# A change to a kernel

A Trainium2 kernel in raw Bass. Each change is traced through the code before it is run; then its result is given, and at the end why.

## The inputs

From the reference program:

~~~python
D_MODEL = 2048
BATCH = 1
SEQ = 256
DEPTH = 1
CONV_WIDTH = D_MODEL // 2
CONV_K = 3
HEAD_DIM = 128
ATTN_WIDTH = D_MODEL // 2
N_HEADS = ATTN_WIDTH // HEAD_DIM
D_FF = 4 * D_MODEL
BLOCK_Q = 128
EPS = 1e-6
SPLIT_SIZES = (CONV_WIDTH, CONV_WIDTH, CONV_WIDTH,
               ATTN_WIDTH, ATTN_WIDTH, ATTN_WIDTH,
               N_HEADS, D_MODEL, D_MODEL)
IN_COLS = sum(SPLIT_SIZES)
SPLIT_POINTS = tuple(int(v) for v in np.cumsum(SPLIT_SIZES)[:-1])
ATTN_WIDTH_2 = D_MODEL // 2
ATTN_HEAD_DIM = 128
N_ATTN_HEADS = ATTN_WIDTH_2 // ATTN_HEAD_DIM
SSM_WIDTH = D_MODEL - ATTN_WIDTH_2
SSM_HEAD_DIM = 64
N_SSM_HEADS = SSM_WIDTH // SSM_HEAD_DIM
N_SSM_GROUPS = 2
SSM_HEADS_PER_GROUP = N_SSM_HEADS // N_SSM_GROUPS
D_STATE = 128
SSM_CONV = 4
SSM_CHUNK = 256
SSM_CONV_CH = SSM_WIDTH + 2 * N_SSM_GROUPS * D_STATE
MOBA_BLOCK = 256
MOBA_TOPK = 3
MOBA_Q_CHUNK = 32
REL_BUCKETS = 32
REL_MAX_DIST = 128
FFN_DIM = 5632
FFN_CONV = 3
_drawn_inputs = setup_inputs
def setup_inputs(seed=0):
    out = dict(first_inputs(seed))
    for name, value in second_inputs(seed + 1).items():
        if name != "x":
            out[name + "_2"] = value
    return out
def setup_inputs(seed=0):
    import zlib
    import numpy as np
    out = dict(_drawn_inputs(seed))
    spreads = {}
    factors = {'g_mix': 2.786,
     'b_gate': 8.0,
     'g_mlp': 3.231,
     'g_final': 2.797,
     'b_ada_2': 3.964,
     'norm_mix_g_2': 3.108,
     'rel_bias_2': 3.818,
     'attn_norm_g_2': 5.19,
     'conv_ssm_b_2': 32.357,
     'd_skip_2': 196.433,
     'ssm_norm_g_2': 5.956,
     'norm_ffn_g_2': 3.938,
     'conv_ffn_b_2': 21.662}
    for name, (base, spread) in spreads.items():
        noise = np.random.default_rng([zlib.crc32(name.encode()), seed]).standard_normal(out[name].shape)
        drawn = base * np.exp(spread * noise) if base else spread * noise
        out[name] = __import__('jax').numpy.asarray(drawn.astype(out[name].dtype))
    for name, factor in factors.items():
        out[name] = (out[name] * factor).astype(out[name].dtype)
    return out
~~~

## The kernel

This version passes the check below. Parts that the changes do not touch are left out, as marked.

~~~python
from collections import namedtuple
from contextlib import ExitStack
import numpy as np
import concourse.bass as bass
from concourse import mybir
from concourse.alu_op_type import AluOpType as ALU
F32 = mybir.dt.float32
F32R = mybir.dt.float32r
ACT = mybir.ActivationFunctionType
AX_X = mybir.AxisListType.X
P = 128
T = 256
D = 2048
NC = D // P
# ... lines 15 to 33 left out
POOL_LOWS = 3
VEC_SIZES = [("g_mix", 16), ("g_mlp", 16), ("b_gate", 32), ("conv_w", 24), ("b_f", 8), ("g_final", 16),
# ... lines 36 to 46 left out
STREAM = [("gate", 16), ("conv_in", 16), ("conv_mul", 8), ("v", 8), ("qk", 16), ("gate2", 16), ("branch", 16), ("mix", 16),
          ("ff", FF_GROUPS * GROUP1), ("in2", 20), ("heads", 3 * N_HEADS), ("out2", 16),
          ("ffn", FFN_GROUPS * GROUP2)]
PAIR0, _n = {}, 0
for _name, _size in STREAM:
    PAIR0[_name] = _n
    _n += _size // 2
ADA0 = {"gate": 0, "conv_in": 10, "v": 26, "qk": 32, "mix": 48, "ff": 64}
# ... lines 55 to 57 left out
CHUNKS = {"h%d" % (_i + 1): NC * _i for _i in range(4)}
# ... lines 59 to 64 left out
def build(nc, t):
    with ExitStack() as ctx:
# ... lines 67 to 71 left out
        def sem(name):
            if name not in sems:
                sems[name] = ctx.enter_context(nc.semaphore(name.replace(".", "_")))
            return sems[name]
# ... lines 76 to 79 left out
        X = sb("X", [P, NC, T])
        H = sb("H", [P, NC, 2 * T], F32R)
# ... lines 82 to 116 left out
        def V(name, i=0, n=1):
            return vec[:, bass.ds(VEC_AT[name] + i, n)]
# ... lines 119 to 125 left out
        conv = [work(6), work(7)]
# ... lines 127 to 156 left out
        def xb(i, n=1):
            return flat(X[:, bass.ds(i, n), :])
# ... lines 159 to 161 left out
        def piece(sp, pair, s, tiles, tile_pair, first=False):
            if not first:
                sp.wait_ge(sem("w_split"), 4 * pair + s + 1)
            cols = tiles.shape[2]
            lo, up = (0, PIECE) if s % 2 == 0 else (PIECE, cols)
            if cols < 2 * PIECE:
                cut = (cols // P + 1) // 2 * P
                lo, up = (0, cut) if s % 2 == 0 else (cut, cols)
            src = tiles[bass.ds(2 * tile_pair + s // 2, 1), :, lo:up].rearrange("a p c -> (a p) c")
            sp.dma_start(w_raw[:, s, 0:up - lo], src).then_inc(sem("w_landed%d" % s), 16)
        def stream(sp, pair0, pairs, tiles, tile_pair0):
            with sp.Fori(0, pairs) as i:
                for s in range(4):
                    piece(sp, pair0 + i, s, tiles, tile_pair0 + i)
        def cast_high0(act, A, slot):
            act.wait_ge(sem("w_landed%d" % slot), 16)
            A(w_hi[:, slot, :], w_raw[:, slot, :], ACT.Copy).then_inc(sem("w_high"), 1)
        def load_c_row(engine, n):
            engine.dma_start(c_rows[n], bass.AP(t["c_row"].tensor, n * ADA_K, [[0, P], [1, ADA_K]]))\
                .then_inc(sem("c_landed"), 16)
        def ssm_y(dve, STT, j):
            dve.wait_ge(sem("ssm.out"), 2 * j + 2)
            STT(zb(2 * j), zb(2 * j), V("d_skip", j), bank[5][:, 0:256], ALU.mult, ALU.add)\
                .then_inc(sem("ssm.y"), 1)
# ... lines 186 to 195 stand in the diff
            load_c_row(sp, 0)
            sp.dma_start(wf_raw[:, :, :], t["w_f"]).then_inc(sem("wf_landed"), 16)
            sp.dma_start(con[:, :], t["consts"]).then_inc(sem("con_landed"), 16)
            sp.dma_start(wdt_raw[:, :, :], t["w_dt"]).then_inc(sem("wdt_landed"), 16)
            sp.dma_start(rel[0:REL_BUCKETS, :], t["rel_bias"]).then_inc(sem("con_landed"), 16)
            stream(sp, PAIR0["gate"] + 1, 7, t["w_gate"], 1)
            stream(sp, PAIR0["conv_in"], PAIR0["gate2"] - PAIR0["conv_in"], t["w_z"], 0)
            stream(sp, PAIR0["gate2"], 8, t["w_gate"], 8)
            stream(sp, PAIR0["branch"], 8, t["w_branch"], 0)
            stream(sp, PAIR0["mix"], 8, t["w_mix"], 0)
            sp.wait_ge(sem("branch.operand"), 8 + N_HEADS)
            sp.dma_start(relhot, t["rel_onehot"]).then_inc(sem("hot_landed"), 16)
            with sp.Fori(0, FF_GROUPS) as g:
                stream(sp, PAIR0["ff"] + 16 * g, 8, t["w_ff1"], 8 * g)
                stream(sp, PAIR0["ff"] + 16 * g + 8, 8, t["w_ff2"], 8 * g)
            stream(sp, PAIR0["in2"], PAIR0["out2"] - PAIR0["in2"], t["w_in2"], 0)
            stream(sp, PAIR0["out2"], 8, t["w_out2"], 0)
            with sp.Fori(0, FFN_GROUPS) as g:
                stream(sp, PAIR0["ffn"] + 19 * g, 11, t["w_up"], 11 * g)
                stream(sp, PAIR0["ffn"] + 19 * g + 11, 8, t["w_down"], 8 * g)
            for n, (m, size) in enumerate(OUT_PARTS):
                sp.wait_ge(sem("final.out"), n + 1)
                sp.dma_start(t["out"][:, m:m + size, :], Z[:, m:m + size, :]).then_inc(sem("out_stored"), 16)
            sp.wait_ge(sem("out_stored"), 16 * len(OUT_PARTS))
        @block.tensor
        def _(pe):
            def mm(out, lhsT, rhs, start, stop):
                return nc.tensor.matmul(out, lhsT, rhs, start=start, stop=stop, skip_group_check=True)
            def keep_warm(n):
                for _ in range(n):
                    mm(bank[5][:, :], wn[:, 0:P], wn[:, :], True, True)
            def unit(pair, par, buf, chunks, operand=None, operand_base=0, two_banks=False, between=None, fresh=False):
                cut = FIRST_CHUNKS if chunks == NC else (chunks + 1) // 2
                pe.wait_ge(sem("bank_read"), 2 * (pair - fresh) + par + 1)
                for h, (k0, n) in enumerate(((0, cut), (cut, chunks - cut))):
                    if h and between:
                        between()
                    pe.wait_ge(sem("w_split"), CREDIT + 4 * pair + 2 * par + h + 1)
                    dst = bank[2 * h + par] if two_banks else bank[par]
                    def high(c):
                        start = c == 0 and (h == 0 or two_banks)
                        return mm(dst[:, :], w_hi[:, 2 * par + h, c * P:(c + 1) * P], buf[:, k0 + c, :], start, False)
                    def low(c):
# ... lines 239 to 245 stand in the diff
                            end = low(c)
                        else:
                            low(c)
                            end = high(c)
                    end.then_inc(sem("piece_used"), 1)
            def pair_of_units(pair, *args, **kwargs):
                for par in range(2):
                    unit(pair, par, *args, **kwargs)
            def joined_unit(pair, buf, chunks):
                cut = FIRST_CHUNKS if chunks == NC else (chunks + 1) // 2
                pe.wait_ge(sem("bank_read"), 2 * pair + 2)
                for k in range(chunks):
                    h, c = (0, k) if k < cut else (1, k - cut)
                    if c == 0:
                        pe.wait_ge(sem("w_split"), CREDIT + 4 * pair + 2 + h + 1)
                    high, low = (w[:, 2 + h, c * P:(c + 1) * P] for w in (w_hi, w_lo))
# ... lines 262 to 266 left out
            def token_sums(squares, weight, first=False, done=False):
                for b in range(2):
                    last = mm(bank[4][:, b:b + 1], squares[:, b * P:(b + 1) * P], weight, first and b == 0, done)
                if done:
                    last.then_inc(sem("norm.summed"), 1)
            def spread(name):
                pe.wait_ge(sem("norm.inverse"), NTH[name])
                mm(spread_out, ones[:, :], R[:, :], True, True).then_inc(sem("norm.spread"), 1)
            def pair_high_first(pair, operand_base, pool_base):
                for par in range(2):
                    pe.wait_ge(sem("bank_read"), 2 * pair + par + 1)
                out = bank[2:4]
                for k in range(NC):
                    h, lhs = k // FIRST_CHUNKS, slice(k % FIRST_CHUNKS * P, (k % FIRST_CHUNKS + 1) * P)
                    if k % FIRST_CHUNKS == 0:
                        pe.wait_ge(sem("w_split"), CREDIT + 4 * pair + h + 3)
                    pe.wait_ge(sem("h_high"), operand_base + k + 1)
                    for par in range(2):
                        mm(out[par][:, 0:T], w_hi[:, 2 * par + h, lhs], H[:, k, 0:T], k == 0, False)
                        mm(out[par][:, T:2 * T], w_lo[:, 2 * par + h, lhs], H[:, k, 0:T], False, False)
                first = list(range(2 * POOL_LOWS))
# ... lines 288 to 294 stand in the diff
                        end = mm(out[par][:, T:2 * T], w_hi[:, 2 * par + h, lhs], H[:, k, T:2 * T], False, k == NC - 1)
                        if k == NC - 1:
                            end.then_inc(sem("piece_used"), 2 - par)
                        elif k == FIRST_CHUNKS - 1 and par == 0:
                            end.then_inc(sem("piece_used"), 1)
            def sum_squares(name):
                pe.wait_ge(sem("norm.squares"), NTH[name])
                if NTH[name] > 1 and name != "ng1":
                    pe.wait_ge(sem("norm.root"), NTH[name] - 1)
# ... lines 304 to 310 stand in the diff
            for b in range(2):
                last = mm(bank[6][:, b:b + 1], ss[:, b * P:(b + 1) * P], ones[:, 0:1], b == 0, True)
            last.then_inc(sem("n1.tok"), 1)
            with pe.Fori(2, 8) as i:
                pair_of_units(PAIR0["gate"] + i, H, NC)
            def narrow(w, rows, nth):
                pe.wait_ge(sem("wn_split"), nth)
                for k in range(NC):
                    last = mm(bank[5][0:rows, :], w[:, k, :], H[:, k, :], k == 0, k == NC - 1)
                last.then_inc(sem("soft.rows"), 1)
            def turn_narrow(heads, nth):
                pe.wait_ge(sem("soft.copied"), nth)
                pe.wait_ge(sem("sel_ready"), 2)
                sel = small[0:2 * heads, SEL_AT[heads]:SEL_AT[heads] + heads]
                for b in range(2):
                    out = bank[4][:, b * heads:(b + 1) * heads]
                    mm(out, narrow_rows[0:2 * heads, b * P:(b + 1) * P], sel, b == 0, False)
# ... lines 328 to 330 left out
            pair_of_units(PAIR0["conv_in"], H, NC)
            turn_narrow(8, 1)
            with pe.Fori(1, 8) as i:
                pair_of_units(PAIR0["conv_in"] + i, H, NC)
# ... lines 335 to 339 left out
            with pe.Fori(0, 8) as i:
                pair_of_units(PAIR0["conv_mul"] + i, H, NC)
            with pe.Fori(0, 7) as i:
                pair_of_units(PAIR0["qk"] + i, H, NC)
            def attention(name, tl, k_step, k0, v0, fill, out_sem, out0, ahead):
                def scores(h):
# ... lines 346 to 349 left out
                    q, k = tl.qs[h % 2], zb(k0 + k_step * h)
# ... lines 351 to 383 left out
            attention("at1", at1, 2, 17, 32, lambda h, par: unit(PAIR0["gate2"] + h, par, H, NC), "branch.operand", 8,
                      ahead=lambda: pair_of_units(PAIR0["qk"] + 7, H, NC))
            pair_of_units(PAIR0["branch"], B, NC, "branch.operand", two_banks=True)
            with pe.Fori(1, 8) as i:
                pair_of_units(PAIR0["branch"] + i, B, NC, two_banks=True)
            with pe.Fori(0, 8) as i:
                pair_of_units(PAIR0["mix"] + i, U, NC, "merged")
            unit(PAIR0["ff"], 0, H, NC, "h_ready", CHUNKS["h2"])
            sum_squares("n2")
            unit(PAIR0["ff"], 1, H, NC)
            def ff1(g, first=0):
                with pe.Fori(first, 8) as i:
                    pair_of_units(PAIR0["ff"] + 16 * g + i, H, NC)
            def ff2(g, pairs=8):
                with pe.Fori(0, pairs) as i:
                    pair_of_units(PAIR0["ff"] + 16 * g + 8 + i, U, NC, "ff.u_ready", 16 * g)
# ... lines 400 to 409 left out
            token_sums(ss, epsb[:, 0:1], first=True)
# ... lines 411 to 413 left out
            token_sums(conv[1], ones[:, 0:1], done=True)
# ... lines 415 to 441 left out
            pair_high_first(PAIR0["in2"], CHUNKS["h3"], 0)
            pair_of_units(PAIR0["in2"] + 1, H, NC, fresh=True)
            with pe.Fori(2, 6) as i:
                pair_of_units(PAIR0["in2"] + i, H, NC)
            narrow(wdt, 32, 2)
            pair_of_units(PAIR0["in2"] + 6, H, NC)
            turn_narrow(16, 2)
            pair_of_units(PAIR0["in2"] + 7, H, NC)
            pair_of_units(PAIR0["in2"] + 8, H, NC)
# ... lines 451 to 453 left out
            pair_of_units(PAIR0["in2"] + 9, H, NC)
# ... lines 455 to 496 left out
            def outputs(h):
# ... lines 498 to 501 left out
                elif h % 2 == 0:
# ... lines 503 to 508 left out
            def head_slot(i):
# ... lines 510 to 513 left out
                elif what == 0 and i:
                    between = lambda: turn(h - 1)
                unit(PAIR0["heads"] + i // 2, i % 2, H, NC, between=between)
# ... lines 517 to 527 left out
            def half_unit(pair, slot, half, first=0, end=FIRST_CHUNKS):
                if first == 0:
                    pe.wait_ge(sem("w_split"), CREDIT + 4 * pair + slot + 1)
                for c in range(first, end):
                    k = 8 * half + c
                    if slot == 0:
                        pe.wait_ge(sem("out2.operand"), k + 1)
# ... lines 535 to 553 left out
            token_sums(ss, ones[:, 0:1], first=True)
# ... lines 555 to 566 left out
            with pe.Fori(2, 7) as i:
                pair_of_units(PAIR0["out2"] + i, B, NC)
            def last_pair(name, pair, buf, chunks):
# ... lines 570 to 572 left out
                token_sums(ss, ones[:, 0:1], first=True)
# ... lines 574 to 608 left out
            def ffn_group(g, first=0, down_pairs=8):
                pair = PAIR0["ffn"] + 19 * g
                with pe.Fori(first, FFN_BLOCKS) as i:
                    pair_of_units(pair + i, H, NC)
                first_down(pair + FFN_BLOCKS, FFN_BLOCKS * g)
                with pe.Fori(1, down_pairs) as i:
                    pair_of_units(pair + FFN_BLOCKS + i, U, FFN_BLOCKS)
            pair_high_first(PAIR0["ffn"], CHUNKS["h4"], POOL_LOWS)
            pair_of_units(PAIR0["ffn"] + 1, H, NC, fresh=True)
# ... lines 618 to 624 left out
        def _(act):
# ... lines 626 to 633 left out
            def load_sigmoid():
                A(small[:, 16:17], V("g_mix"), ACT.Sigmoid)
# ... lines 636 to 639 left out
            def take_half(pair, par, scale=1.0, slot=None, other=False):
                used = 2 * par + 2 if slot is None else slot + 1
                act.wait_ge(sem("piece_used"), CREDIT + 4 * pair + used)
                src = bank[par + 2 * other if slot is None else slot]
                A(half[par], src[:, T:2 * T], ACT.Copy, scale=scale).then_inc(sem("halves"), 1)
            def root(name, count=D, eps=0):
                src = bank[bank_of_sum[name]] if name in bank_of_sum else bank[4]
                act.wait_ge(sem("norm.summed"), NTH[name])
                if NTH[name] > 1 and name != "ng1":
                    act.wait_ge(sem("norm.inverse"), NTH[name] - 1)
                out, sums = (token_root, bank[4][:, 0:2]) if name in BY_TOKEN else (src[:, T:2 * T], src[:, 0:T])
                A(out, sums, ACT.Sqrt, bias=epsb[:, eps:eps + 1], scale=1.0 / count).then_inc(sem("norm.root"), 1)
            act.wait_ge(sem("ones_ready"), 1)
            load_sqrt()
            act.wait_ge(sem("gain_landed"), 16)
            def first_chunks(i):
# ... lines 656 to 665 stand in the diff
                A(zb(4 * i, 4), xb(4 * i, 4), ACT.Square).then_inc(sem("x_squares"), 1)
            def c_sigmoid(n):
                act.wait_ge(sem("c_landed"), 16 * n + 16)
                A(c_sigs[n], c_rows[n], ACT.Sigmoid).then_inc(sem("c_sig"), 1)
            def plain(pair, par, chunk=None, ahead=True, cast_ahead=False, scale=1.0):
                if cast_ahead:
                    cast_high(pair + 1, par, 0)
                take_half(pair, par, scale, other=cast_ahead)
                if not cast_ahead:
                    cast_high(pair + 1, par, 0)
                cast_high(pair + 1, par, 1)
                if chunk is not None and ahead:
                    load_ada(chunk + 2, par)
            for par in range(2):
                plain(PAIR0["gate"], par)
                square(2 * par)
                square(2 * par + 1)
            for par in range(2):
                plain(PAIR0["gate"] + 1, par)
# ... lines 685 to 689 left out
            load_ada(ADA0["gate"], 0)
            load_ada(ADA0["gate"] + 1, 1)
# ... lines 692 to 694 left out
            for par in range(2):
                plain(PAIR0["gate"] + 2, par)
            with act.Fori(0, 5) as i:
                for par in range(2):
                    plain(PAIR0["gate"] + 3 + i, par, ADA0["gate"] + 2 * i + par)
# ... lines 700 to 718 left out
            with act.Fori(0, 4) as i:
                for par in range(2):
                    plain(PAIR0["conv_mul"] + i, par)
                    act.wait_ge(sem("conv_mul.y"), 2 * i + par + 1)
                    act.sem_inc(sem("wait_over"), 1)
# ... lines 724 to 787 left out
            with act.Fori(0, 8) as i:
                for par in range(2):
                    pair, m = PAIR0["branch"] + i, 2 * i + par
                    act.wait_ge(sem("branch.gated"), 2 * m + 2)
                    A(sig[par], flat(G[:, bass.ds(m, 1), 0, :]), ACT.Sigmoid, bias=V("b_gate", m)).then_inc(sem("gates_open"), 1)
                    A(wide[par], flat(G[:, bass.ds(m, 1), 1, :]), ACT.Sigmoid, bias=V("b_gate", 16 + m)).then_inc(sem("gates_open"), 1)
# ... lines 794 to 799 left out
                    act.sem_inc(sem("wait_over"), 1)
                    A(ob(U, m, 0), conv[par], ACT.Copy).then_inc(sem("merged_high"), 1)
            c_sigmoid(1)
            with act.Fori(0, 8) as i:
                for par in range(2):
# ... lines 805 to 809 left out
                    A(ob(H, m, 0), xb(m), ACT.Copy, scale=V("g_mlp", m)).then_inc(sem("h_high"), 1)
# ... lines 811 to 813 left out
            def ff1_unit(pair, par, m, u, chunk):
# ... lines 815 to 818 left out
                A(conv[par], wide[par], ACT.Square).then_inc(sem("ff.u_full"), 1)
                cast_high(pair + 1, par, 1)
                load_ada(chunk + 2, par)
            def ff2_unit(pair, par, m, block, chunk, squares=False):
# ... lines 823 to 825 left out
                if squares:
                    act.wait_ge(sem("ff.x"), m + 1)
                    A(wide[par], xb(block), ACT.Square).then_inc(sem("ff.squared"), 1)
                    A(conv[par], xb(block), ACT.Square, scale=V("g_final", block)).then_inc(sem("ff.squared_g"), 1)
                if chunk is not None:
                    load_ada(chunk + 2, par)
            def ff2_last():
                cast_high(PAIR0["in2"], 1, 0)
                act.sem_inc(sem("halves"), 1)
# ... lines 835 to 851 left out
            for k in range(NC):
                act.wait_ge(sem("normed"), k + 1)
                A(H[:, k, 0:T], zb(16 + k), ACT.Identity, bias=mod[:, k:k + 1]).then_inc(sem("h_high"), 1)
            root("n3b")
            def conv_sigmoid(m, par):
                act.wait_ge(sem("in2_conv.conv"), m + 1)
                A(sig[par], conv[par], ACT.Sigmoid).then_inc(sem("in2_conv.sig"), 1)
# ... lines 859 to 866 left out
            def soft_steps():
                A(small[:, 480:496], V("a_log", 0, 16), ACT.Exp).then_inc(sem("a_exp"), 1)
# ... lines 869 to 901 left out
            def take_out(h):
# ... lines 903 to 906 left out
                A(attn_out[:, h, :], bank[7][:, 0:256], ACT.Copy, scale=V("g_attn", h)).then_inc(sem("at2.out"), 1)
# ... lines 908 to 917 left out
            def ssm_high(k):
                act.wait_ge(sem("ssm.normed"), k + 1)
                A(ob(B, k, 0), work(4 + k % 4), ACT.Copy).then_inc(sem("out2.high"), 1)
            def head_slot(i):
# ... lines 922 to 924 left out
                elif what == 0 and i:
# ... lines 926 to 942 left out
            def attn_high(h):
                act.wait_ge(sem("attn.normed"), h + 1)
# ... lines 945 to 958 left out
            def gained(block):
                A(zb(block), xb(block), ACT.Copy, scale=V("g_out", block)).then_inc(sem("down.gained"), 1)
            def last_squares(name, units):
                act.sem_inc(sem("halves"), 1)
                act.wait_ge(sem(name + ".x"), units)
                A(wide[1], xb(NC - 1), ACT.Square).then_inc(sem(name + ".squared"), 1)
            def gated_unit(name, pair, par, m, block, gate, squares, ahead=True, first=False, slot=None):
                if first:
                    cast_high(pair + 1, par, 0)
                take_half(pair, par, mod[:, bass.ds(gate + block, 1)], slot)
# ... lines 969 to 971 left out
                if ahead and not first:
# ... lines 973 to 990 left out
            for k in range(NC):
                act.wait_ge(sem("normed"), NC + k + 1)
                A(H[:, k, 0:T], zb(16 + k), ACT.Identity, bias=mod[:, 48 + k:49 + k]).then_inc(sem("h_high"), 1)
            def ffn_group(g, final, first=False):
                pair = PAIR0["ffn"] + 19 * g
                load_sigmoid()
                def up(i, cast_ahead=False, other=False):
# ... lines 998 to 1003 left out
                    act.wait_ge(sem("up.conv"), 2 * FFN_BLOCKS * g + 2 * i + 1)
                    A(sig[0], conv[0], ACT.Sigmoid).then_inc(sem("up.sig"), 1)
# ... lines 1006 to 1010 left out
                up(0, cast_ahead=True, other=first)
# ... lines 1012 to 1016 left out
                for par in range(2):
                    gated_unit("down", pair, par, 16 * g + par, par, 80, final, first=True)
# ... lines 1019 to 1023 left out
            ffn_group(0, False, first=True)
# ... lines 1025 to 1031 left out
        def _(dve):
# ... lines 1033 to 1039 left out
            def split_low(pair, par, h):
                slot = 2 * par + h
                dve.wait_ge(sem("w_high"), 4 * pair + slot + 1)
                TT(w_lo[:, slot, :], w_raw[:, slot, :], w_hi[:, slot, :].bitcast(F32), ALU.subtract)\
# ... lines 1044 to 1064 left out
                dve.wait_ge(sem("norm.inverse"), NTH[name])
            def inverse_by_token(name):
                dve.wait_ge(sem("norm.root"), NTH[name])
                link(v.reciprocal(token_inverse, token_root))
                TT(R[:, :].rearrange("p (b t) -> p b t", b=2), ident.unsqueeze(1).to_broadcast([P, 2, P]),
                   token_inverse.unsqueeze(2).to_broadcast([P, 2, P]), ALU.mult).then_inc(sem("norm.inverse"), 1)
                dve.wait_ge(sem("norm.spread"), 1 + BY_TOKEN.index(name))
            v.memset(epsb[:, 0:1], EPS)
            v.memset(epsb[:, 1:2], EPS * EPS)
            v.memset(rel[REL_BUCKETS:REL_BUCKETS + 1, :], 1.0).then_inc(sem("rel_ones"), 1)
            v.memset(ones[:, :], 1.0).then_inc(sem("ones_ready"), 1)
            dve.sem_inc(sem("w_split"), CREDIT)
            dve.sem_inc(sem("piece_used"), CREDIT)
            dve.sem_inc(sem("bank_read"), 2)
            dve.sem_inc(sem("ada_acc"), 1)
            dve.sem_inc(sem("ada_credit"), 1)
            dve.wait_ge(sem("gain_landed"), 16)
# ... lines 1082 to 1094 stand in the diff
                if chunk is not None:
                    add_ada(chunk, 0, par)
                n = add_halves(pair, par, total[par])
                split_low(pair + 1, par, 0)
                dve.wait_ge(sem("bank_read"), n)
                TT(out, total[par], scale, ALU.mult).then_inc(sem(name + ".out"), 1)
                split_low(pair + 1, par, 1)
            def raw_unit(pair, par):
                add_halves(PAIR0["gate"] + pair, par, flat(G[:, pair:pair + 1, par, :]))
                split_low(PAIR0["gate"] + pair + 1, par, 0)
                split_low(PAIR0["gate"] + pair + 1, par, 1)
            def add_squares(n, size, other):
                dve.wait_ge(sem("x_squares"), n)
                link(TT(zb(0, size), zb(0, size), zb(other, size), ALU.add))
            raw_unit(0, 0)
            add_squares(2, 4, 4)
# ... lines 1111 to 1119 left out
            plain_normed("gate", PAIR0["gate"] + 2, 0, flat(G[:, 2:3, 0, :]))
            dve.wait_ge(sem("bank_read"), 2 + 2 * PAIR0["gate"] + 4)
            first_gates = G[:, 0:2, :, :].rearrange("p a b t -> p (a b) t")
            TT(first_gates, first_gates, R[:, :].unsqueeze(1).to_broadcast([P, 4, T]), ALU.mult)\
                .then_inc(sem("gate.out"), 4)
            link(TT(R_squared, R[:, :], R[:, :], ALU.mult))
            plain_normed("gate", PAIR0["gate"] + 2, 1, flat(G[:, 2:3, 1, :]))
            dve.wait_ge(sem("gate.out"), 6)
# ... lines 1128 to 1130 left out
            TT(wf[:, :, 8:16], wf_raw, wf[:, :, 0:8].bitcast(F32), ALU.subtract).then_inc(sem("wn_split"), 1)
            silu_row(0)
            with dve.Fori(0, 5) as i:
                for par in range(2):
                    plain_normed("gate", PAIR0["gate"] + 3 + i, par, flat(G[:, bass.ds(i + 3, 1), par, :]),
                                 ADA0["gate"] + 2 * i + par)
# ... lines 1137 to 1148 left out
            TT(wdt[:, :, 16:32], wdt_raw, wdt[:, :, 0:16].bitcast(F32), ALU.subtract).then_inc(sem("wn_split"), 1)
# ... lines 1150 to 1152 left out
            for b in range(2):
                s = slice(8 * b, 8 * b + 8)
                link(STT(y[:, s], bank[4][:, s], small[:, 2 + b:3 + b], V("b_f", 0, 8), ALU.mult, ALU.add))
# ... lines 1156 to 1159 left out
            STT(logf, y, 0.0, l, ALU.min, ALU.subtract).then_inc(sem("f.logs"), 1)
# ... lines 1161 to 1163 left out
            with dve.Fori(0, 4) as i:
                for par in range(2):
# ... lines 1166 to 1172 left out
                    TS(conv[par], u, V("conv_w", 16 + m), None, ALU.mult).then_inc(sem("tap"), 1)
                    dve.wait_ge(sem("tap"), 3 * m + 1)
                    STT(conv[par][:, 1:T], u[:, 0:T - 1], V("conv_w", 8 + m), conv[par][:, 1:T], ALU.mult, ALU.add)\
                        .then_inc(sem("tap"), 1)
                    dve.wait_ge(sem("tap"), 3 * m + 2)
                    STT(conv[par][:, 2:T], u[:, 0:T - 2], V("conv_w", m), conv[par][:, 2:T], ALU.mult, ALU.add)\
                        .then_inc(sem("tap"), 1)
                    dve.wait_ge(sem("tap"), 3 * m + 3)
                    TT(wide[par], conv[par], zb(2 * m), ALU.mult).then_inc(sem("conv_mul.y"), 1)
                    split_low(pair + 1, par, 1)
                    dve.wait_ge(sem("conv_mul.high"), m + 1)
                    TT(ob(B, m, 1), wide[par], ob(B, m, 0).bitcast(F32), ALU.subtract).then_inc(sem("branch.operand"), 1)
# ... lines 1185 to 1194 left out
            def attention(name, tl, fill, out_sem):
# ... lines 1196 to 1213 left out
                def finish(h):
                    dve.wait_ge(sem(name + ".high"), h + 1)
                    TT(ob(B, 8 + h, 1), bank[7][:, 0:256], ob(B, 8 + h, 0).bitcast(F32), ALU.subtract)\
# ... lines 1217 to 1229 left out
            attention("at1", at1, lambda h, par: plain_normed(
                "gate", PAIR0["gate2"] + h, par, flat(G[:, 8 + h:9 + h, par, :]), total=gate_total), "branch.operand")
            dve.sem_inc(sem("branch.gated"), 4)
            with dve.Fori(0, 8) as i:
                for par in range(2):
# ... lines 1235 to 1237 left out
                    TT(conv[par], bank[2 + par][:, 0:T], half2[par], ALU.add).then_inc(sem("bank_read"), 1)
# ... lines 1239 to 1241 left out
                    dve.wait_ge(sem("bank_read"), 2 + 2 * pair + par + 1)
                    TT(total[par], total[par], sig[par], ALU.mult).then_inc(sem("branch.gated"), 1)
                    TT(conv[par], conv[par], wide[par], ALU.mult).then_inc(sem("branch.gated"), 1)
                    dve.wait_ge(sem("branch.gated"), 4 + 2 * m + 2)
                    TT(conv[par], total[par], conv[par], ALU.add).then_inc(sem("merge"), 1)
                    split_low(pair + 1, par, 1)
                    dve.wait_ge(sem("merged_high"), m + 1)
                    TT(ob(U, m, 1), conv[par], ob(U, m, 0).bitcast(F32), ALU.subtract).then_inc(sem("merged"), 1)
            after_branch[0] = True
            def clear_ss(name):
                if name == "ff":
                    v.memset(ssg, 0.0).then_inc(sem("ff.ssg"), 1)
                v.memset(ss[:, :], 0.0).then_inc(sem(name + ".ss"), 1)
            def add_square(name, par, local):
                dve.wait_ge(sem(name + ".squared"), local + 1)
                dve.wait_ge(sem(name + ".ss"), local + 1)
                TT(ss[:, :], ss[:, :], wide[par], ALU.add).then_inc(sem(name + ".ss"), 1)
            silu_row(1)
            clear_ss("mix")
            with dve.Fori(0, 8) as i:
                for par in range(2):
                    pair, m = PAIR0["mix"] + i, 2 * i + par
                    add_ada(ADA0["mix"] + m, 0, par)
                    n = add_halves(pair, par, total[par])
                    dve.wait_ge(sem("bank_read"), n)
                    TT(xb(m), xb(m), total[par], ALU.add).then_inc(sem("mix.x"), 1)
                    split_low(pair + 1, par, 0)
                    split_low(pair + 1, par, 1)
                    dve.wait_ge(sem("h_high"), CHUNKS["h2"] + m + 1)
                    dve.wait_ge(sem("mix.x"), m + 1)
                    STT(ob(H, m, 1), xb(m), V("g_mlp", m), ob(H, m, 0).bitcast(F32), ALU.mult, ALU.subtract)\
                        .then_inc(sem("h_ready"), 1)
                    add_square("mix", par, m)
            dve.wait_ge(sem("mix.ss"), 1 + NC)
            dve.sem_inc(sem("norm.squares"), 1)
            inverse("n2")
            def ff_group(g, final):
                pair = PAIR0["ff"] + 16 * g
                with dve.Fori(0, 8) as i:
                    for par in range(2):
# ... lines 1282 to 1289 left out
                        TT(ob(U, u, 1), conv[par], ob(U, u, 0).bitcast(F32), ALU.subtract).then_inc(sem("ff.u_ready"), 1)
# ... lines 1291 to 1293 left out
                def second(i, par):
# ... lines 1295 to 1305 left out
                    if final:
# ... lines 1307 to 1309 left out
                        TT(ssg, ssg, conv[par], ALU.add).then_inc(sem("ff.ssg"), 1)
# ... lines 1311 to 1315 left out
            def modulation(first, end):
                cols = slice(first, end)
                link(TT(mod[:, cols], ada_sum[:, cols], ada_sum[:, ADA_BLOCKS + first:ADA_BLOCKS + end], ALU.add))
                link(TT(mod[:, cols], mod[:, cols], V("b_ada", first, end - first), ALU.add))
            for g in range(FF_GROUPS):
                if g == FF_GROUPS - 1:
                    dve.wait_ge(sem("ada_acc"), 1 + ADA0["ff"] + 32 * g)
                    modulation(0, 48)
                    STT(small[:, 24:25], V("g_final", NC - 1), V("g_final", NC - 1), epsb[:, 0:1], ALU.mult, ALU.add)
                    link(STT(g1[:, :], mod[:, 16:32], 1.0, V("g_mix2", 0, 16), ALU.add, ALU.mult))
                    link(TT(g1[:, :], g1[:, :], V("g_final", 0, 16), ALU.mult))
# ... lines 1327 to 1333 left out
            STT(conv[1], xb(NC - 1), small[:, 24:25], xb(NC - 1), ALU.mult, ALU.mult).then_inc(sem("ff.squared_g"), 1)
            dve.sem_inc(sem("bank_read"), 1)
            dve.sem_inc(sem("norm.squares"), 2)
            def modulated(gain, shift, chunks, normed, pair):
                for k in range(NC):
                    STT(zb(16 + k), xb(k), gain[:, k:k + 1], spread_out, ALU.mult, ALU.mult).then_inc(sem("normed"), 1)
                    if k == 3:
                        split_low(pair, 1, 1)
                dve.sem_inc(sem("h_ready"), POOL_LOWS)
                for k in range(POOL_LOWS, NC):
                    dve.wait_ge(sem("h_high"), chunks + k + 1)
                    dve.wait_ge(sem("normed"), normed + k + 1)
                    STT(H[:, k, T:2 * T], zb(16 + k), mod[:, shift + k:shift + k + 1], H[:, k, 0:T].bitcast(F32),
                        ALU.add, ALU.subtract).then_inc(sem("h_ready"), 1)
            inverse_by_token("n3")
            modulated(g1, 0, CHUNKS["h3"], 0, PAIR0["in2"])
# ... lines 1350 to 1363 left out
            def conv_unit(pair, par, m, out, split_ahead=False):
# ... lines 1365 to 1367 left out
                TS(conv[par], u, V("ssm_w", 36 + m), V("ssm_b", m), ALU.mult, ALU.add).then_inc(sem("tap"), 1)
                for d in range(1, 4):
                    dve.wait_ge(sem("tap"), TAPS["in2_conv"] + 3 * m + d)
                    step = STT(conv[par][:, d:T], u[:, 0:T - d], V("ssm_w", 36 - 12 * d + m), conv[par][:, d:T],
                               ALU.mult, ALU.add)
                    step.then_inc(sem("tap" if d < 3 else "in2_conv.conv"), 1)
                split_low(pair + 1, par, 1)
                dve.wait_ge(sem("in2_conv.sig"), m + 1)
                dve.wait_ge(sem("in2_conv.conv"), m + 1)
                TT(out, conv[par], sig[par], ALU.mult).then_inc(sem("in2_conv.out"), 1)
            def channels_and_gate(i, split_ahead=False):
# ... lines 1379 to 1382 left out
                dve.sem_inc(sem("in2.z_raw"), 1)
# ... lines 1384 to 1397 left out
            link(STT(g2[:, :], mod[:, 64:80], 1.0, V("g_ffn", 0, 16), ALU.add, ALU.mult))
# ... lines 1399 to 1405 left out
            for b in range(2):
                s = slice(16 * b, 16 * b + 16)
                link(TT(y[:, s], bank[4][:, s], V("dt_bias", 0, 16), ALU.add))
# ... lines 1409 to 1465 left out
            def ssm_normed(k):
                if k >= 4:
                    dve.wait_ge(sem("out2.operand"), k - 3)
                STT(work(4 + k % 4), zb(2 * k), V("g_ssm", k), R_group[k // 4], ALU.mult, ALU.mult)\
                    .then_inc(sem("ssm.normed"), 1)
            def ssm_low(k):
                dve.wait_ge(sem("out2.high"), k + 1)
                TT(ob(B, k, 1), work(4 + k % 4), ob(B, k, 0).bitcast(F32), ALU.subtract).then_inc(sem("out2.operand"), 1)
            def head_slot(i):
# ... lines 1475 to 1482 left out
                if i < NC:
                    STT(xb(i), xb(i), V("g_final", i), R2, ALU.mult, ALU.mult).then_inc(sem("n3.x"), 1)
# ... lines 1485 to 1490 left out
                dve.sem_inc(sem("at2.qkv"), 1)
# ... lines 1492 to 1510 left out
            def attn_normed(h, n):
                TT(attn_out[:, h:h + n, :], attn_out[:, h:h + n, :], spread_out.unsqueeze(1).to_broadcast([P, n, T]), ALU.mult)\
                    .then_inc(sem("attn.normed"), n)
            def attn_low(h, n):
                dve.wait_ge(sem("out2.high"), 8 + h + n)
                TT(B[:, 8 + h:8 + h + n, T:2 * T], attn_out[:, h:h + n, :], B[:, 8 + h:8 + h + n, 0:T].bitcast(F32), ALU.subtract)\
                    .then_inc(sem("out2.operand"), n)
# ... lines 1518 to 1532 left out
            def gated(name, pair, par, m, block, gate, squares, ahead=True, first=False, slot=None):
                if first:
# ... lines 1535 to 1538 left out
                STT(total[par], src[:, 0:T], mod[:, bass.ds(gate + block, 1)], half[par], ALU.mult, ALU.add)\
                    .then_inc(sem("bank_read"), 1)
                if ahead and not squares and not first:
# ... lines 1542 to 1547 left out
                if ahead and squares and not first:
# ... lines 1549 to 1553 left out
            def gated_last(name, pair, gate, units):
                joined_result(pair)
                STT(xb(NC - 1), bank[1][:, 0:T], mod[:, gate + NC - 1:gate + NC], xb(NC - 1), ALU.mult, ALU.add)\
                    .then_inc(sem(name + ".x"), 1)
                dve.wait_ge(sem(name + ".x"), units)
                dve.sem_inc(sem("bank_read"), 1)
# ... lines 1560 to 1570 left out
            modulated(g2, 48, CHUNKS["h4"], NC, PAIR0["ffn"])
            def ffn_conv(pair, par, m, n):
                dve.wait_ge(sem("bank_read"), n)
                u = total[par]
                TS(conv[par], u, V("ffn_w", 176 + m), V("ffn_b", m), ALU.mult, ALU.add).then_inc(sem("tap"), 1)
                dve.wait_ge(sem("tap"), TAPS["up"] + 2 * m + 1)
                STT(conv[par][:, 1:T], u[:, 0:T - 1], V("ffn_w", 88 + m), conv[par][:, 1:T], ALU.mult, ALU.add)\
                    .then_inc(sem("tap"), 1)
                dve.wait_ge(sem("tap"), TAPS["up"] + 2 * m + 2)
                STT(conv[par][:, 2:T], u[:, 0:T - 2], V("ffn_w", m), conv[par][:, 2:T], ALU.mult, ALU.add)\
                    .then_inc(sem("up.conv"), 1)
            def ffn_group(g, final, first=False):
                pair = PAIR0["ffn"] + 19 * g
                def up(i, split_ahead=False, other=False):
# ... lines 1585 to 1594 left out
                    TT(wide[1], conv[0], sig[0], ALU.mult).then_inc(sem("up.silu"), 1)
# ... lines 1596 to 1599 left out
                    dve.wait_ge(sem("up.conv"), m + 2)
                    TT(wide[0], wide[1], conv[1], ALU.mult).then_inc(sem("up.act"), 1)
                    dve.wait_ge(sem("u_high"), FF_GROUPS * FF_BLOCKS + j + 1)
                    TT(ob(U, i, 1), wide[0], ob(U, i, 0).bitcast(F32), ALU.subtract).then_inc(sem("ffn.u_ready"), 1)
                    split_low(pair + i + 1, 1, 1)
                up(0, split_ahead=True, other=first)
# ... lines 1606 to 1610 left out
                for par in range(2):
                    gated("down", pair, par, 16 * g + par, par, 80, final, first=True)
# ... lines 1613 to 1617 left out
            ffn_group(0, False, first=True)
            with dve.Fori(1, FFN_GROUPS - 1) as g:
                ffn_group(g, False)
            ffn_group(FFN_GROUPS - 1, True)
            gated_last("down", PAIR0["ffn"] + 19 * FFN_GROUPS - 1, 80, FFN_GROUPS * NC)
            inverse_by_token("n5")
            dve.wait_ge(sem("down.gained"), NC)
            for m, size in OUT_PARTS:
                TT(Z[:, m:m + size, :], Z[:, m:m + size, :], spread_out.unsqueeze(1).to_broadcast([P, size, T]), ALU.mult)\
                    .then_inc(sem("final.out"), 1)
        @block.gpsimd
        def _(pool):
            def gate_row(h):
                if h == 1:
                    pool.wait_ge(sem("ada_acc"), 1 + ADA0["qk"] + 16)
                if h >= 2:
                    pool.wait_ge(sem("at1.biased"), h - 1)
                row = bass.AP(t["gate_rows"].tensor, h * 384, [[0, P], [1, 384]])
                pool.dma_start(key_bias[h % 2], row).then_inc(sem("row_landed%d" % (h % 2)), 16)
# ... lines 1637 to 1642 stand in the diff
            pool.wait_ge(sem("rows_stored"), 16)
            for h in range(N_HEADS):
                gate_row(h)
                mask_row(h)
            def modulated_low(shift, chunks, normed):
                for k in range(POOL_LOWS):
                    pool.wait_ge(sem("normed"), normed + k + 1)
# ... lines 1650 to 1656 stand in the diff
            pool.wait_ge(sem("relrow_ready"), 1)
            pool.dma_start(t["rel_rows"], relrow.unsqueeze(1).to_broadcast([N_HEADS, 23, REL_W])).then_inc(sem("rows_stored"), 16)
            pool.wait_ge(sem("rows_stored"), 32)
            def bias_rows(h):
                if h >= 2:
                    pool.wait_ge(sem("at2.biased"), 2 * h - 2)
                rows = bass.AP(t["rel_rows"].tensor, h * 23 * REL_W + 127, [[REL_W - 16, 8], [REL_W - 1, 16], [1, 256]])
                pool.dma_start(relb[h % 2], rows).then_inc(sem("relb_landed%d" % (h % 2)), 16)
            def decay_row(h):
                if h >= 2:
                    pool.wait_ge(sem("ssm.exp"), h - 1)
                row = bass.AP(t["dec_rows"].tensor, h * 384, [[0, P], [1, 384]])
                pool.dma_start(at2.dec[h % 2], row).then_inc(sem("row_landed%d" % (h % 2)), 16)
            def decay_exponents(h):
                pool.wait_ge(sem("row_landed%d" % (h % 2)), 16 * (N_HEADS // 2 + h // 2 + 1))
                before, behind, later = (dec_cols[:, n, h:h + 1] for n in range(3))
                tile = at2.dec[h % 2]
                nc.gpsimd.tensor_scalar(tile[:, 0:128], tile[:, 0:128], before, 0.0, ALU.subtract, ALU.min)
                nc.gpsimd.tensor_scalar(tile[:, 128:256], tile[:, 128:256], behind, 0.0, ALU.add, ALU.min)
                nc.gpsimd.tensor_scalar(tile[:, 256:384], tile[:, 256:384], later, 0.0, ALU.subtract, ALU.min)\
# ... lines 1677 to 1693 left out
            modulated_low(48, CHUNKS["h4"], NC)
# ... lines 1695 to 1712 left out
    on = dist >= 0
# ... lines 1714 to 1723 left out
def layout(a):
# ... lines 1725 to 1735 left out
    vectors = {
        "g_mix": columns(a["g_mix"]), "g_mlp": columns(a["g_mlp"]), "b_gate": columns(a["b_gate"]),
# ... lines 1738 to 1748 left out
    arrays = {
# ... lines 1750 to 1754 left out
        "w_gate": gates,
# ... lines 1756 to 1790 left out
~~~

## The check

Each version is built for the chip and then run in the instruction-level simulator with its race detector on. The run must end, and the outputs must be finite and agree with the reference within bounds. A version can fail by a data race, a semaphore race, a deadlock, NaN or inf, wrong values, a read of memory that it has not written, or a refusal by the build. The simulator fills memory that was never written with NaN and refuses most reads of bytes that still belong to an earlier tile.

## Change 1, to the kernel above

~~~diff
--- before.py
+++ after.py
@@ -186,10 +186,11 @@
         @block.sync
         def _(sp):
             sp.dma_start(vec[:, 0:NC], t["vectors"][:, 0:NC]).then_inc(sem("gain_landed"), 16)
+            piece(sp, 0, 0, t["w_gate"], 0, first=True)
             for i in range(4):
                 sp.dma_start(X[:, 4 * i:4 * i + 4, :], t["x"][:, 4 * i:4 * i + 4, :]).then_inc(sem("x_landed%d" % i), 16)
-                if i < 2:
-                    piece(sp, 0, i, t["w_gate"], 0, first=True)
+                if i == 1:
+                    piece(sp, 0, 1, t["w_gate"], 0, first=True)
             for s in (2, 3):
                 piece(sp, 0, s, t["w_gate"], 0, first=True)
             sp.dma_start(vec[:, NC:VEC_N], t["vectors"][:, NC:VEC_N]).then_inc(sem("vec_landed"), 16)
@@ -239,7 +240,12 @@
                         stop = c == n - 1 and (h == 1 or two_banks)
                         return mm(dst[:, T:2 * T], w_lo[:, 2 * par + h, c * P:(c + 1) * P], buf[:, k0 + c, 0:T], False, stop)
                     for c in range(n):
-                        if par == 0 and operand and c % 2 == 0:
+                        if par == 0 and operand == "first" and c % 2 == 0:
+                            i = (k0 + c) // 4
+                            pe.wait_ge(sem("h_ready"), 3 * i + (3 if c % 4 == 2 else 2))
+                            if c % 4 == 2:
+                                pe.wait_ge(sem("pool_low"), i + 1)
+                        elif par == 0 and operand and c % 2 == 0:
                             pe.wait_ge(sem(operand), operand_base + k0 + min(c + 2, n))
                         if c % 2 == 0:
                             high(c)
@@ -288,7 +294,7 @@
                 for k in first[POOL_LOWS:] + first[:POOL_LOWS] + list(range(2 * POOL_LOWS, NC)):
                     h, lhs = k // FIRST_CHUNKS, slice(k % FIRST_CHUNKS * P, (k % FIRST_CHUNKS + 1) * P)
                     if k < POOL_LOWS:
-                        pe.wait_ge(sem("pool_low"), pool_base + k + 1)
+                        pe.wait_ge(sem("pool_low"), 4 + pool_base + k + 1)
                     else:
                         pe.wait_ge(sem("h_ready"), operand_base + k + 1)
                     for par in range(2):
@@ -304,7 +310,7 @@
                 out = bank[bank_of_sum[name]] if name in bank_of_sum else bank[4]
                 squares = {"ng0": ss_group[0], "ng1": ss_group[1]}[name] if name in ("ng0", "ng1") else ss[:, :]
                 mm(out[:, 0:T], ones[:, :], squares, True, True).then_inc(sem("norm.summed"), 1)
-            pair_of_units(PAIR0["gate"], H, NC, "h_ready", CHUNKS["h1"])
+            pair_of_units(PAIR0["gate"], H, NC, "first")
             pair_of_units(PAIR0["gate"] + 1, H, NC)
             pe.wait_ge(sem("ones_ready"), 1)
             sum_squares("n1")
@@ -656,10 +662,11 @@
                 act.wait_ge(sem("x_landed%d" % i), 16)
                 for k in range(4 * i, 4 * i + 4):
                     A(H[:, k, 0:T], X[:, k, :], ACT.Copy, scale=V("g_mix", k)).then_inc(sem("h_high"), 1)
+            cast_high0(act, A, 0)
             for i in range(4):
                 first_chunks(i)
-                if i < 2:
-                    cast_high0(act, A, i)
+                if i == 1:
+                    cast_high0(act, A, 1)
             cast_high0(act, A, 2)
             cast_high0(act, A, 3)
             def square(i):
@@ -1082,13 +1089,15 @@
             def first_low(i):
                 dve.wait_ge(sem("w_high"), i + 1)
                 TT(w_lo[:, i, :], w_raw[:, i, :], w_hi[:, i, :].bitcast(F32), ALU.subtract).then_inc(sem("w_split"), 1)
+            first_low(0)
             for i in range(4):
-                for k in range(4 * i, 4 * i + 4):
+                for k in range(4 * i, 4 * i + 3):
                     dve.wait_ge(sem("h_high"), k + 1)
                     STT(H[:, k, T:2 * T], X[:, k, :], V("g_mix", k), H[:, k, 0:T].bitcast(F32), ALU.mult, ALU.subtract)\
                         .then_inc(sem("h_ready"), 1)
-                if i < 2:
-                    first_low(i)
+                if i == 1:
+                    first_low(1)
+            dve.sem_inc(sem("h_ready"), 4)
             first_low(2)
             first_low(3)
             def plain_normed(name, pair, par, out, chunk=None, total=total, scale=R[:, :]):
@@ -1637,6 +1646,15 @@
             def mask_row(h):
                 pool.wait_ge(sem("row_landed%d" % (h % 2)), 16 * (h // 2 + 1))
                 nc.gpsimd.tensor_tensor(key_bias[h % 2], key_bias[h % 2], MASK, ALU.add).then_inc(sem("at1.bias_ready"), 1)
+            pool.wait_ge(sem("gain_landed"), 16)
+            for i in range(4):
+                k = 4 * i + 3
+                pool.wait_ge(sem("x_landed%d" % i), 16)
+                nc.gpsimd.tensor_scalar(conv[i % 2], X[:, k, :], V("g_mix", k), None, ALU.mult).then_inc(sem("pool_link"), 1)
+                pool.wait_ge(sem("pool_link"), i + 1)
+                pool.wait_ge(sem("h_high"), k + 1)
+                nc.gpsimd.tensor_tensor(H[:, k, T:2 * T], conv[i % 2], H[:, k, 0:T].bitcast(F32), ALU.subtract)\
+                    .then_inc(sem("pool_low"), 1)
             pool.wait_ge(sem("con_landed"), 32)
             pool.wait_ge(sem("f.rows"), 1)
             pool.dma_start(t["gate_rows"], gate_rows).then_inc(sem("rows_stored"), 16)
@@ -1650,7 +1668,7 @@
                     pool.wait_ge(sem("h_high"), chunks + k + 1)
                     nc.gpsimd.tensor_scalar(zb(16 + k), zb(16 + k), mod[:, shift + k:shift + k + 1], None, ALU.add)\
                         .then_inc(sem("pool_link"), 1)
-                    pool.wait_ge(sem("pool_link"), normed // NC * POOL_LOWS + k + 1)
+                    pool.wait_ge(sem("pool_link"), 4 + normed // NC * POOL_LOWS + k + 1)
                     nc.gpsimd.tensor_tensor(H[:, k, T:2 * T], zb(16 + k), H[:, k, 0:T].bitcast(F32), ALU.subtract)\
                         .then_inc(sem("pool_low"), 1)
             modulated_low(0, CHUNKS["h3"], 0)
~~~

### Trace

1. The hunks, in the diff's order.
 - SP: `piece(sp, 0, 0, ...)` moves ahead of the four X loads. Piece 1 stays after X load 1. Touches `w_raw`, `w_landed0`, `x_landed%d`.
 - PE `unit`: a new `"first"` mode waits on `h_ready` at 3i+2 or 3i+3, and on `pool_low` at i+1.
 - PE `pair_high_first`: the `pool_low` threshold rises by 4.
 - PE: the first gate pair uses `"first"` in place of `"h_ready", CHUNKS["h1"]`.
 - ACT: the cast of slot 0 moves before `first_chunks(0)`; slot 1 stays after `first_chunks(1)`.
 - DVE: `first_low(0)` moves to the front; low parts are written for three of every four chunks; `dve.sem_inc(sem("h_ready"), 4)` is added.
 - Pool: chunks 3, 7, 11, 15 get their low part through `conv[0]`/`conv[1]`, with `pool_link` and `pool_low`.
 - Pool `modulated_low`: the `pool_link` threshold rises by 4.

2. SP, ACT and DVE start order. Can the early weight piece deadlock? SP issues gain, piece 0, X0, X1, piece 1, X2, X3, pieces 2 and 3. ACT waits for gain, `w_landed0`, X0, X1, `w_landed1`, X2, X3, then slots 2 and 3. Each awaited DMA is issued with no wait in front of it, since `first=True` skips `w_split`. `w_high` is incremented in slot order 0, 1, 2, 3, and `first_low(i)` waits for i+1. DVE's `first_low(0)` needs only the cast that ACT does first. `w_split` still rises in slot order. No cycle appears.

3. Pool arithmetic. Is each operand legal and written? X, `vec`, `conv` and H are used as SBUF operands. Pool waits for `gain_landed` 16 and `x_landed%d` 16 before it reads `V("g_mix", k)` and `X[:, k, :]`. It waits for `h_high` k+1 (4, 8, 12, 16) before reading the high part, which ACT produces in k order. The result x*g minus high matches DVE's formula, and the tensor_tensor subtraction into H is the form already in `modulated_low`.

4. Reuse of `conv`. At i=0 Pool writes `conv[0]`, waits `pool_link` 1, and subtracts. i=1 uses `conv[1]` and waits 2. i=2 writes `conv[0]` again while the i=0 subtraction may still be reading. The Trainium skill's GPSIMD page says a core starts the next instruction as soon as it finishes its share, and core k keeps partitions 16k to 16k+15. Both instructions use the same partitions, so each core has finished its own i=0 read first. Later DVE writes of `conv` in conv_mul come after PE has waited `pool_low` 4. Whether another early tensor shares work(6) or work(7) is in omitted lines.

5. Renumbered Pool counts. The first section makes four `pool_link` and four `pool_low` increments. For h3, `pool_link` waits become 4+0+k+1 = 5, 6, 7; for h4, 4+3+k+1 = 8, 9, 10. PE's `pool_low` waits become 5..7 with `pool_base` 0 and 8..10 with `POOL_LOWS`. These agree. The inserted section stands before `con_landed` and waits on nothing produced after it.

6. `h_ready` totals. DVE makes 12 STT increments and then adds 4, total 16, so later bases such as `CHUNKS["h2"]` = 16 remain correct. For `"first"`, chunks 0 and 1 need 2; chunk 2 needs 3 and chunk 3 needs `pool_low` 1. At i=1 the thresholds are 5 and 6. At i=3 they are 11 and 12, with `pool_low` 4. Counted on STT increments alone, each threshold covers exactly its chunks.

7. But can the added 4 arrive before the STTs it follows? The end of the DVE sequence is:
 - `dve.wait_ge(sem("h_high"), 15)`;
 - `STT(H[:, 14, T:2 * T], ...).then_inc(sem("h_ready"), 1)`;
 - `dve.sem_inc(sem("h_ready"), 4)`.
 `if i == 1` puts nothing between them at i=3. The `h_high` wait is for ACT's chunk 14, not for a DVE completion. No wait on `h_ready` itself stands before the increment.

8. The PSUM page separates engine instructions from sequencer-only semaphore operations: the sequencer waits for earlier instructions to be dispatched, not completed, so a bare increment can fire with the producer in flight. It names an increment attached to the producer, or one on a drain, as the completion signal. This `sem_inc` is neither. The DVE page likewise says its drain is not a data-visibility fence.

9. Values on that schedule. Suppose chunks 0 to 13 of DVE's share are done: `h_ready` is 11. STT 14 is in flight and the bare increment makes it 15. PE's wait for 12 passes without STT 14. If only 9 or 10 STTs have completed when it fires, the value is 13 or 14, and even the wait for 11 passes without chunk 12 or 13.

10. Does another wait close it? The companion wait `pool_low` 4 follows Pool's subtraction of chunk 15, which depends on ACT's `h_high` 16 and not on STT 14. `w_split` for the second half of unit 0 is made by `first_low(1)`, ahead of STTs 12 to 14. So PE can read `H[:, 14, T:2T]` unordered with its write: the same hole seen as a data race.

11. Is this a convention elsewhere? `gated_last` waits `name + ".x"` to its final count before `dve.sem_inc(sem("bank_read"), 1)`, and mix waits `mix.ss` before incrementing `norm.squares`. In `modulated` the `h_ready` bump stands before that section's `h_ready` STTs, when the previous ones were already consumed, and nothing lower is awaited. The new bump follows increments whose exact partial counts PE still awaits, so those cases do not cover it.

12. Weighing. Starts, Pool operands and renumbered counts close. The open fault is the unattached +4 on `h_ready`: PE's waits for 11 and 12 can be met either by STT completions or by the bump. A semaphore race is the forecast, with the resulting read of chunk 14's low part as its data-race face. The doubt is whether the simulator treats a bare DVE increment as ordered behind the STTs, in which case the change passes.

Verdict before the run: it fails with a semaphore race (chance of passing: 36 in 100).

### Result

The version failed with a semaphore race.

~~~text
SemaphoreRace: DVE (I-9068) increments semaphore 120:h_ready from 12 to 16 and is not ordered after PE (I-654)'s wait for it >= 2, which can be met by DVE (I-9043) (incremented it to 1), DVE (I-9045) (incremented it to 2) and also by this update: on hardware the wait may pass after either.
~~~

## Trying a fix

Steps 7 to 9 found it: I-9068 is the bare `dve.sem_inc(sem("h_ready"), 4)`, 12 to 16, and PE's wait for 2 counts I-9043 and I-9045. A DVE wait for all 12 attached increments orders the bump after every counted one.

~~~diff
--- before.py
+++ after.py
@@ -1098,4 +1098,5 @@
                 if i == 1:
                     first_low(1)
+            dve.wait_ge(sem("h_ready"), 12)
             dve.sem_inc(sem("h_ready"), 4)
             first_low(2)
~~~

The twelve STTs alone reach 12, so the new wait ends without help from PE, and the bump comes after the increments counted by PE's waits at 2 to 12. The total stays 16. No cycle arises, since the STTs need only ACT and landed data. What remains is a fault the first message hid, such as Pool's reuse of `conv` or an alias of `work(6)` and `work(7)` in left-out lines. Chance of passing: 82 in 100.

The patched version passed the check.

The run confirms that a DVE wait for the 12 attached increments orders the bump, and that no fault in the left-out lines, where the forecast could only guess, makes the check fail; the patched version was not run on a chip. The patch cures the fault. It gives up DVE issuing `first_low(2)` before the last STT completes. Giving the extra 4 to the `k == 14` STT's own `.then_inc` would need no wait, untried.

## Why change 1 failed

An increment that a wait for at least a count did not count is safe when it is ordered after that wait, or after the increments that the wait counted. That a bare increment can overtake engine work comes from the Trainium skill's PSUM page. The kernel before the change had 16 increments here, each attached to its STT.

A chip could be harmed too: with 11 STTs complete, 11 + 4 = 15 passes PE's wait for 12 and chunk 14's low part may be read stale (not run).

The trace in hindsight. The forecast was right. Steps 7 and 8 decided it, and they hold. One clause of step 4 is too wide: the i=2 write of `conv[0]` cannot meet the i=0 subtraction, because Pool first waits for `pool_link` 2, which the i=1 multiplication raises only after every core has finished that subtraction; the step's conclusion stands. Steps 9 and 12 follow the waits for 11 and 12, while the message names the wait for 2, which the bump's 4 could also meet; the cause is the same. The result settles the doubt in step 12: the checker does not treat a bare DVE increment as ordered behind the STTs. The hole of step 10 has this same cause, and the patched version closes it. That version keeps the Pool section and the new `pool_low` and `pool_link` counts, so steps 3 and 5 stand in the simulator. Step 4 left the sharing of `conv` open, since it rests on left-out lines; the check found no fault there.

To carry over. When a change tops up a semaphore with a bare `sem_inc` to keep later bases, check, for each lower wait on that semaphore, that the top-up is ordered after the increments which that wait counts, or after the wait itself; program order behind attached increments does not supply that order.
